# A change to a kernel

A Trainium2 kernel in Tile for eight cores. Each change is traced through the code before it is run; then its result is given, and at the end why.

## The inputs

From the reference program:

~~~python
D_MODEL = 1024
BATCH = 1
SEQ = 512
DEPTH = 1
HEAD_DIM = 64
BRANCH_WIDTH = D_MODEL // 2
N_BRANCHES = 4
Q_BLOCK = 128
FOX_HEADS = BRANCH_WIDTH // HEAD_DIM
LRU_BLOCKS = 8
LRU_BLOCK_DIM = BRANCH_WIDTH // LRU_BLOCKS
CONV_WIDTH = 4
LRU_C = 8.0
NSA_HEADS = BRANCH_WIDTH // HEAD_DIM
NSA_KV_HEADS = 2
NSA_GROUP = NSA_HEADS // NSA_KV_HEADS
NSA_KV_WIDTH = NSA_KV_HEADS * HEAD_DIM
CMP_BLOCK = 32
CMP_STRIDE = 16
CMP_HIDDEN = 2 * HEAD_DIM
SLC_BLOCK = 64
SLC_TOPK = 16
SLC_LOCAL = 2
SLC_FORCE_SCORE = 1e6
WINDOW = 512
SG_CHUNK = 128
SG_GROUPS = 8
SG_GROUP_DIM = BRANCH_WIDTH // SG_GROUPS
NORM_EPS = 1e-6
NEG_INF = -1e30
kernel_name = "hybrid_fox_rglru_nsa_sgmlp_block"
~~~

The reference program's inputs, by name, type and shape, before any split over the cores:

~~~text
x: bfloat16 [1, 512, 1024]
norm_g: bfloat16 [1, 1024]
w_in: bfloat16 [1, 1024, 10528]
b_forget: bfloat16 [1, 8]
qn_a: bfloat16 [1, 64]
kn_a: bfloat16 [1, 64]
conv_w: bfloat16 [1, 4, 512]
conv_b: bfloat16 [1, 512]
w_rg_a: bfloat16 [1, 8, 64, 64]
b_rg_a: bfloat16 [1, 512]
w_rg_x: bfloat16 [1, 8, 64, 64]
b_rg_x: bfloat16 [1, 512]
lru_lambda: bfloat16 [1, 512]
qn_c: bfloat16 [1, 64]
kn_c: bfloat16 [1, 64]
cmp_pos: bfloat16 [1, 32, 64]
cmp_k_w1: bfloat16 [1, 2048, 128]
cmp_k_w2: bfloat16 [1, 128, 64]
cmp_v_w1: bfloat16 [1, 2048, 128]
cmp_v_w2: bfloat16 [1, 128, 64]
ln_v_g: bfloat16 [1, 512]
w_spatial: bfloat16 [1, 8, 128, 128]
b_spatial: bfloat16 [1, 8, 128]
w_branch: bfloat16 [1, 4, 512, 1024]
w_out: bfloat16 [1, 1024, 1024]
~~~

## The kernel

This version passes the check below. Lines that stand in the diff are not repeated here, as marked.

~~~python
from concourse import mybir, bass
G = [list(range(8))]
ALL = ("core_a", "core_b", "hbm")
BF = mybir.dt.bfloat16
F32 = mybir.dt.float32
ACT = mybir.ActivationFunctionType
OP = mybir.AluOpType
AX = mybir.AxisListType
EPS = 1e-6
NEG = -1e30
C = dict(qa=0, ka=512, va=1024, fa=1536, ga=1544, xb=2056, gb=2568, qc=3080, kcc=3592, vcc=3720,
         ksc=3848, vsc=3976, kwc=4104, vwc=4232, gate=4360, gc=4384, ud=4896, vd=5408, gd=5920, mg=6432)
def input_shard_spec():
    return {
        "b_forget": (None, ALL),
        "conv_w": (None, None, ALL),
        "conv_b": (None, ALL),
        "w_rg_a": (None, ALL, None, None),
        "b_rg_a": (None, ALL),
        "w_rg_x": (None, ALL, None, None),
        "b_rg_x": (None, ALL),
        "lru_lambda": (None, ALL),
        "ln_v_g": (None, ALL),
        "w_spatial": (None, ALL, None, None),
        "b_spatial": (None, ALL, None),
        "w_branch": (None, None, None, ALL),
    }
def kernel(tc, ins, outs):
    nc = tc.nc
    out = outs[0]
    act = nc.scalar.activation
    V, P, PE = nc.vector, nc.gpsimd, nc.tensor
    LNEXP, EXPTANH, GELU = "natural_log_exp_and_others", "exp_and_others", "gelu_and_others"
    from contextlib import ExitStack
    with ExitStack() as es:
        ET = mybir.EngineType
        first = tc.manual_schedule(engines={ET.Activation, ET.DVE, ET.Pool, ET.PE})
# ... lines 38 to 46 stand in the diff
        def Z(name="z"):
            return zp.tile([128, 512], F32, name="z")
        aset = nc.scalar.preload_act_table_set
# ... lines 50 to 58 stand in the diff
        grp = pid // 4
        wv = ins["w_in"][0].rearrange("(k p) c -> p k c", p=128)
        def seg(tile, off, name, idx=None):
            base = C[name]
            src = wv[:, :, base:base + 512] if idx is None else wv[:, :, base:base + 128]
            i = pid if idx is None else idx
            nc.sync.dma_start(out=tile[:, :, off:off + 64], in_=src[:, :, bass.ds(i * 64, 64)])
        wB = T([128, 8, 128], BF, "wB"); seg(wB, 0, "ka"); seg(wB, 64, "ksc", idx=grp)
        wA = T([128, 8, 128], BF, "wA"); seg(wA, 0, "qa"); seg(wA, 64, "qc")
        wF = T([128, 8, 64], BF, "wF"); seg(wF, 0, "kwc", idx=grp)
        wK = T([128, 8, 260], BF, "wK")
        wg32 = T([128, 8, 32], BF, "wg32")
# ... lines 71 to 79 stand in the diff
            nc.sync.dma_start(out=w1[64 * h:64 * h + 64], in_=ins[w][0].rearrange("(s d) h -> d s h", d=64)[:, bass.ds(q4 * 8, 8), :])
# ... lines 81 to 86 stand in the diff
            t = T([128, 8, 128], BF, f"wM{n}")
            b = C["mg"] + n * 1024
            nc.sync.dma_start(out=t[:], in_=wv[:, :, b:b + 1024][:, :, bass.ds(pid * 128, 128)])
            wM.append(t)
        wb = T([128, 4, 4, 128], BF, "wb")
        nc.sync.dma_start(out=wb[:].rearrange("p n j c -> p n (j c)"),
                          in_=ins["w_branch"][0].rearrange("n (p j) c -> p n (j c)", j=4))
        half = pid % 2
        wo = T([128, 8, 512], BF, "wo")
        wov = ins["w_out"][0].rearrange("(k p) c -> p k c", p=128)
        nc.sync.dma_start(out=wo[:], in_=wov[:, :, bass.ds(half * 512, 512)])
        xsl = T([128, 512], BF, "xsl")
        nc.sync.dma_start(out=xsl[:], in_=ins["x"][0][bass.ds((pid // 2) * 128, 128), bass.ds(half * 512, 512)])
        ones1 = T([1, 128], BF, "ones1")
        V.memset(ones1[:], 1.0)
        zer = T([128, 512], BF, "zer")
        V.memset(zer[:], 0.0)
        ident = T([128, 128], BF, "ident")
        P.memset(ident[:], 1.0)
        P.affine_select(out=ident[:], in_=ident[:], pattern=[[-1, 128]], compare_op=OP.is_equal, fill=0.0,
                        base=0, channel_multiplier=1)
        c_eps = T([128, 1], F32, "c_eps")
        V.memset(c_eps[:], EPS)
        c_one = T([128, 1], F32, "c_one")
# ... lines 111 to 118 stand in the diff
        P.memset(bones[64:128, 64:128], 1.0 / 64)
        col = lambda ap: ap.rearrange("(p o) -> p o", o=1)
        ld = P.dma_start
        g4 = T([128, 2], BF, "g4")
        ld(out=g4[0:64, 1:2], in_=col(ins["kn_a"][0]))
        ld(out=g4[64:128, 1:2], in_=col(ins["kn_c"][0]))
        ld(out=g4[0:64, 0:1], in_=col(ins["qn_a"][0]))
        ld(out=g4[64:128, 0:1], in_=col(ins["qn_c"][0]))
        gain = T([128, 2], F32, "gain")
# ... lines 128 to 146 stand in the diff
            V.scalar_tensor_tensor(out=sq[:, t, :], in0=xs[:, t, :], scalar=1.0, in1=xs[:, t, :], op0=OP.mult, op1=OP.mult,
                                   accum_out=ss[:, t:t + 1])
# ... lines 149 to 205 stand in the diff
                        base=0, channel_multiplier=1)
        tri = T([128, 512], BF, "tri")
        P.memset(tri[:], 1.0)
        P.affine_select(out=tri[:], in_=tri[:], pattern=[[1, 512]], compare_op=OP.is_ge, fill=0.0,
                        base=0, channel_multiplier=-1)
        bfg = T([128, 1], BF, "bfg")
        ld(out=bfg[:], in_=ins["b_forget"][0:1, 0:1].broadcast_to([128, 1]))
        lam = T([64, 1], BF, "lam")
        ld(out=lam[:], in_=col(ins["lru_lambda"][0]))
        cw = T([64, 5], BF, "cw")
        ld(out=cw[:, 0:4], in_=ins["conv_w"][0].rearrange("j c -> c j"))
        ld(out=cw[:, 4:5], in_=col(ins["conv_b"][0]))
        brg = T([128, 1], BF, "brg")
        ld(out=brg[0:64, :], in_=col(ins["b_rg_a"][0]))
        ld(out=brg[64:128, :], in_=col(ins["b_rg_x"][0]))
        wrg = T([64, 128], BF, "wrg")
        ld(out=wrg[:, 0:64], in_=ins["w_rg_a"][0, 0])
        ld(out=wrg[:, 64:128], in_=ins["w_rg_x"][0, 0])
        w2 = T([128, 128], BF, "w2")
        ld(out=w2[:, 0:64], in_=ins["cmp_k_w2"][0])
        ld(out=w2[:, 64:128], in_=ins["cmp_v_w2"][0])
        wsp = T([128, 128], BF, "wsp")
        ld(out=wsp[:], in_=ins["w_spatial"][0, 0])
        bsp = T([1, 128], BF, "bsp")
        ld(out=bsp[:], in_=ins["b_spatial"][0, 0:1, :])
        lng = T([128, 64], BF, "lng")
# ... lines 232 to 238 stand in the diff
        cm01 = T([128, 4, 32], F32, "cm01")
        P.memset(cm01[:], 1.0)
        P.affine_select(out=cm01[:], in_=cm01[:], pattern=[[128, 4], [-16, 32]], compare_op=OP.is_ge, fill=0.0,
                        base=-31, channel_multiplier=1)
        cmneg = T([128, 4, 32], F32, "cmneg")
# ... lines 244 to 261 stand in the diff
            ps, pm = z
            rr = rot.tile([128, 512], F32, name="rr")
            act(rr[lo:], pm[lo:], ACT.Ln, bias=c_eps[lo:])
            act(rr[lo:], rr[lo:], ACT.Exp, scale=-0.5)
            V.scalar_tensor_tensor(out=dst[lo:, :], in0=ps[lo:, :], scalar=gain[lo:, gi:gi + 1], in1=rr[lo:, :],
                                   op0=OP.mult, op1=OP.mult)
# ... lines 268 to 292 stand in the diff
        V.scalar_tensor_tensor(out=nx[:], in0=xf[:], scalar=-1.0, in1=xf[:], op0=OP.mult, op1=OP.min)
        lk = T([64, 4], F32, "lk")
        V.tensor_scalar_mul(lk[:, 0:1], lam[:], -1.0)
        V.tensor_tensor(out=lk[:, 1:2], in0=lk[:, 0:1], in1=lam[:], op=OP.min)
        act(lk[:, 1:2], lk[:, 1:2], ACT.Exp)
        act(lk[:, 1:2], lk[:, 1:2], ACT.Ln, bias=c_one[0:64, :])
        V.scalar_tensor_tensor(out=lk[:, 2:3], in0=lk[:, 0:1], scalar=0.0, in1=lk[:, 1:2], op0=OP.max, op1=OP.add)
        V.tensor_scalar_mul(lk[:, 3:4], lk[:, 2:3], -4.0)
        act(nx[:], nx[:], ACT.Exp)
        act(nx[:], nx[:], ACT.Ln, bias=c_one[:])
        gt = T([128, 4, 3], F32, "gt")
        act(gt[:], fg[:, :, 1:4], ACT.Exp, scale=-1.0)
# ... lines 305 to 326 stand in the diff
        aset(GELU)
        gv = T([128, 4, 64], F32, "gv")
        act(gv[:], vdz[:], ACT.Gelu)
        bst = T([128, 4, 6], F32, "bst")
        for t in range(4):
            V.bn_stats(out=bst[:, t, :], in_=gv[:, t, :])
        bsta = T([128, 8, 24], F32, "bsta")
# ... lines 334 to 339 stand in the diff
        gu = T([128, 512], BF, "gu")
# ... lines 341 to 354 stand in the diff
            act(th[:], ps[:], ACT.Tanh, scale=0.5)
            o = T([128, 512], BF, name)
# ... lines 357 to 451 stand in the diff
        V.tensor_copy(bst2[:].rearrange("p t (r s) -> p t r s", s=6), bv)
        for t in range(4):
            V.bn_aggr(out=mv[:, t, :], in_=bst2[:, t, :])
# ... lines 455 to 491 stand in the diff
        kcT = T([128, 32], BF, "kcT")
        V.memset(kcT[:], 0.0)
# ... lines 494 to 556 stand in the diff
            cc.wait_inc(cc.sems[0], 16, acquire=[mT[:]])
        fp = Z()
        for k in range(8):
            PE.matmul(fp[:], lhsT=mT[:, k, :], rhs=wo[:, k, :], start=(k == 0), stop=(k == 7))
        fin = T([128, 512], BF, "fin")
        V.scalar_tensor_tensor(out=fin[:], in0=fp[:], scalar=0.5, in1=xsl[:], op0=OP.mult, op1=OP.add)
        fall = T([128, 8, 512], BF, "fall")
        with tc.collective(replica_groups=G, shared_outs=[fall[:]], sems=1) as cc:
            cc.remote_dma_broadcast_einops(fall[:], fin[:], remote_sem=cc.sems[0], repeat="R p f -> S p R f")
            cc.wait_inc(cc.sems[0], 16, acquire=[fall[:]])
        ov = out[0].rearrange("(t p) c -> p t c", p=128)
        fv = fall[:].rearrange("p (t h) c -> p t (h c)", h=2)
        for h in range(2):
            (nc.sync if h else nc.scalar).dma_start(out=ov[:, 2 * h:2 * h + 2, :], in_=fv[:, 2 * h:2 * h + 2, :])
~~~

## The check

Each version is built for the chip and then run in the instruction-level simulator with its race detector on. The run must end, and the outputs must be finite and agree with the reference within bounds. A version can fail by a data race, a semaphore race, a deadlock, NaN or inf, wrong values, a read of memory that it has not written, or a refusal by the build. The simulator fills memory that was never written with NaN and refuses most reads of bytes that still belong to an earlier tile. Tile gives a tile its slot at its first write; tiles of one tag take their slots in the order in which the code first writes them, while other ready work may be reordered; a deadlock over slots is found when the kernel is built.

## Change 1, to the kernel above

~~~diff
--- before.py
+++ after.py
@@ -38,9 +38,9 @@
         first.__enter__()
         pool = es.enter_context(tc.sbuf_pool(name="sb", bufs=1))
         rot = es.enter_context(tc.sbuf_pool(name="rot", bufs=2))
-        zp = es.enter_context(tc.psum_pool(name="zp", bufs=4))
+        zp = es.enter_context(tc.psum_pool(name="zp", bufs=3))
         sp = es.enter_context(tc.psum_pool(name="sp", bufs=2))
-        tp = es.enter_context(tc.psum_pool(name="tp", bufs=1))
+        tp = es.enter_context(tc.psum_pool(name="tp", bufs=2))
         yp = es.enter_context(tc.psum_pool(name="yp", bufs=1))
         def T(shape, dt, name):
             return pool.tile(shape, dt, name=name)
@@ -50,9 +50,8 @@
         xs = T([128, 4, 1024], BF, "xs")
         xv = ins["x"][0].rearrange("(t p) d -> p t d", p=128)
         aset(LNEXP)
-        gB = T([128, 1024], BF, "gB")
-        gR = T([1, 1024], BF, "gR")
-        nc.sync.dma_start(out=gR[:], in_=ins["norm_g"][0:1, :])
+        gR = T([8, 128], BF, "gR")
+        nc.sync.dma_start(out=gR[:], in_=ins["norm_g"][0].rearrange("(k d) -> k d", d=128))
         for t in range(4):
             nc.sync.dma_start(out=xs[:, t, :], in_=xv[:, t, :])
         pid = nc.sync.partition_id()
@@ -71,9 +70,7 @@
         seg(wK, 0, "va"); seg(wK, 64, "vsc", idx=grp); seg(wK, 128, "vwc", idx=grp); seg(wK, 192, "vd")
         nc.sync.dma_start(out=wg32[:, :, 0:8], in_=wv[:, :, C["fa"]:C["fa"] + 8])
         nc.sync.dma_start(out=wg32[:, :, 8:32], in_=wv[:, :, C["gate"]:C["gate"] + 24])
-        wE = T([128, 8, 128], BF, "wE"); seg(wE, 0, "xb"); seg(wE, 64, "ud")
         wG = T([128, 8, 128], BF, "wG"); seg(wG, 0, "kcc", idx=grp); seg(wG, 64, "vcc", idx=grp)
-        wD = T([128, 8, 128], BF, "wD"); seg(wD, 0, "gb"); seg(wD, 64, "gd")
         q4 = pid % 4
         w1 = T([128, 8, 128], BF, "w1")
         for h, w in enumerate(("cmp_k_w1", "cmp_v_w1")):
@@ -81,6 +78,8 @@
         posT = T([128, 8], BF, "posT")
         for h in range(2):
             nc.sync.dma_start(out=posT[64 * h:64 * h + 64, :], in_=ins["cmp_pos"][0].rearrange("s d -> d s")[:, bass.ds(q4 * 8, 8)])
+        wE = T([128, 8, 128], BF, "wE"); seg(wE, 0, "xb"); seg(wE, 64, "ud")
+        wD = T([128, 8, 128], BF, "wD"); seg(wD, 0, "gb"); seg(wD, 64, "gd")
         wC = T([128, 8, 128], BF, "wC"); seg(wC, 0, "ga"); seg(wC, 64, "gc")
         wM = []
         for n in range(4):
@@ -111,8 +110,8 @@
         V.memset(c_one[:], 1.0)
         c_tiny = T([128, 1], F32, "c_tiny")
         V.memset(c_tiny[:], 1e-35)
-        ones2 = T([2, 128], BF, "ones2")
-        V.memset(ones2[:], 1.0)
+        ones3 = T([3, 128], BF, "ones3")
+        V.memset(ones3[:], 1.0)
         bones = T([128, 128], BF, "bones")
         P.memset(bones[:], 0.0)
         P.memset(bones[0:64, 0:64], 1.0 / 64)
@@ -128,19 +127,18 @@
         warm = zp.tile([128, 512], F32, name="z")
         for i in range(4):
             PE.matmul(warm[:], lhsT=zer[:, 0:128], rhs=zer[:], start=True, stop=True)
-        for h in range(2):
-            gp = sp.tile([128, 512], F32, name="s")
-            PE.matmul(gp[:], lhsT=ones1[:], rhs=gR[:, 512 * h:512 * h + 512], start=True, stop=True)
-            V.tensor_copy(gB[:, 512 * h:512 * h + 512], gp[:])
-        for i in range(4):
+        for i in range(3):
             PE.matmul(warm[:], lhsT=zer[:, 0:128], rhs=zer[:], start=True, stop=True)
+        gp = sp.tile([128, 8], BF, name="s")
+        PE.transpose(gp[:], gR[:], ident[0:8, 0:8])
+        gT = T([128, 8], BF, "gT")
+        V.tensor_copy(gT[:], gp[:])
         xnT = T([128, 8, 512], BF, "xnT")
         ss = T([128, 4], F32, "ss")
         rs = T([128, 4], F32, "rs")
-        xg = T([128, 4, 1024], BF, "xg")
         xn = T([128, 4, 1024], BF, "xn")
         sq = T([128, 4, 1024], BF, "sq")
-        zB, zA, zF = Z(), Z(), Z()
+        zB, zA, zF = warm, Z(), Z()
         def ss_act(t):
             act(sq[:, t, :], xs[:, t, :], ACT.Square, accum_out=ss[:, t:t + 1])
         def ss_dve(t):
@@ -149,57 +147,55 @@
         def rstd(a, b):
             act(rs[:, a:b], ss[:, a:b], ACT.Ln, scale=1.0 / 1024, bias=c_eps[:])
             act(rs[:, a:b], rs[:, a:b], ACT.Exp, scale=-0.5)
-        def mulg(e, t):
-            e.tensor_mul(xg[:, t, :], xs[:, t, :], gB[:])
         def scale(t):
-            V.tensor_scalar_mul(xn[:, t, :], xg[:, t, :], rs[:, t:t + 1])
+            V.tensor_scalar_mul(xn[:, t, :], xs[:, t, :], rs[:, t:t + 1])
+        def warmup(n, m=128):
+            for _ in range(n):
+                PE.matmul(dummy[:, 0:m], lhsT=zer[:, 0:128], rhs=zer[:, 0:m], start=True, stop=True)
         xps = {}
         def trans(t):
-            xp = (sp if t % 2 else tp).tile([128, 8, 128], BF, name="s" if t % 2 else "pT")
+            xp = tp.tile([128, 8, 128], BF, name="pT")
             for k in range(8):
                 PE.transpose(xp[:, k, :], xn[:, t, k * 128:(k + 1) * 128], ident[:])
             xps[t] = xp
-        def xcopy(t, e):
-            if e is V:
-                V.tensor_copy(xnT[:, :, t * 128:(t + 1) * 128], xps[t][:])
-            else:
-                nc.scalar.copy(xnT[:, :, t * 128:(t + 1) * 128], xps[t][:])
+        def xcopy(t):
+            V.tensor_tensor(out=xnT[:, :, t * 128:(t + 1) * 128], in0=xps[t][:], in1=gT[:].unsqueeze(2).to_broadcast([128, 8, 128]),
+                            op=OP.mult)
         def baf(t):
             for ps, w, lo in ((zB, wB, 0), (zA, wA, 0), (zF, wF, 64)):
                 for k in range(8):
                     PE.matmul(ps[lo:, 128 * t:128 * t + 128], lhsT=w[:, k, :], rhs=xnT[:, k, 128 * t:128 * t + 128],
                               start=(k == 0), stop=(k == 7), skip_group_check=True)
+        dummy = sp.tile([128, 512], F32, name="s")
         ss_act(0)
-        mulg(V, 0)
-        mulg(P, 1)
         rstd(0, 1)
-        ss_act(1)
         scale(0)
         ss_dve(2)
+        ss_act(1)
+        rstd(1, 2)
+        warmup(8)
         trans(0)
-        rstd(1, 2)
-        xcopy(0, V)
-        mulg(V, 2)
+        xcopy(0)
         scale(1)
+        warmup(8)
         trans(1)
         baf(0)
         ss_act(3)
-        mulg(P, 3)
         rstd(2, 4)
-        xcopy(1, V)
+        xcopy(1)
         scale(2)
         trans(2)
         baf(1)
         scale(3)
-        xcopy(2, V)
         trans(3)
+        xcopy(2)
         baf(2)
-        xcopy(3, V)
+        xcopy(3)
         baf(3)
         V.tensor_scalar_mul(gain[:, 0:1], g4[:, 0:1], 0.125)
         V.tensor_copy(gain[:, 1:2], g4[:, 1:2])
         first.__exit__(None, None, None)
-        es.enter_context(tc.manual_schedule(engines={ET.Activation}))
+        es.enter_context(tc.manual_schedule(engines={ET.Activation, ET.PE}))
         maskn = T([128, 128], BF, "maskn")
         P.memset(maskn[:], 0.0)
         P.affine_select(out=maskn[:], in_=maskn[:], pattern=[[-1, 128]], compare_op=OP.is_ge, fill=NEG,
@@ -232,7 +228,7 @@
         ld(out=lng[:], in_=ins["ln_v_g"][0:1, :].broadcast_to([128, 64]))
         onesr = T([1, 64], BF, "onesr")
         V.memset(onesr[:], 1.0)
-        rowm = T([2, 1], F32, "rowm")
+        rowm = T([3, 1], F32, "rowm")
         P.memset(rowm[:], 0.0)
         P.affine_select(out=rowm[:], in_=rowm[:], pattern=[[0, 1]], compare_op=OP.not_equal, fill=-1.0,
                         base=-1, channel_multiplier=1)
@@ -244,18 +240,15 @@
         P.memset(cmneg[:], 0.0)
         P.affine_select(out=cmneg[:], in_=cmneg[:], pattern=[[128, 4], [-16, 32]], compare_op=OP.is_ge, fill=NEG,
                         base=-31, channel_multiplier=1)
-        def ztile(w, m=128, off=0, split=1):
-            ps = Z()
-            n = 512 // split
-            for c in range(split):
-                for k in range(8):
-                    PE.matmul(ps[off:off + m, c * n:c * n + n], lhsT=w[:, k, 0:m], rhs=xnT[:, k, c * n:c * n + n],
-                              start=(k == 0), stop=(k == 7), skip_group_check=True)
+        def ztile(w, ps=None):
+            ps = Z() if ps is None else ps
+            for k in range(8):
+                PE.matmul(ps[:], lhsT=w[:, k, :], rhs=xnT[:, k, :], start=(k == 0), stop=(k == 7))
             return ps
         def qk1(ps, lo):
             s2 = rot.tile([128, 512], BF, name="s2")
             act(s2[lo:], ps[lo:], ACT.Square)
-            pm = Z()
+            pm = tp.tile([128, 512], F32, name="pT")
             PE.matmul(pm[lo:], lhsT=bones[lo:, lo:], rhs=s2[lo:], start=True, stop=True)
             return ps, pm
         def qk2(z, gi, lo, dst):
@@ -268,25 +261,37 @@
         kT = T([128, 512], BF, "kT")
         qT = T([128, 512], BF, "qT")
         kwT = T([128, 512], BF, "kwT")
-        z1 = qk1(zB, 0)
-        z2 = qk1(zA, 0)
-        qk2(z1, 1, 0, kT)
-        z3 = qk1(zF, 64)
-        qk2(z2, 0, 0, qT)
-        qk2(z3, 1, 64, kwT)
         pidv = nc.vector.partition_id()
-        V.tensor_copy(wK[:, :, 256:260],
-                      wg32[:].rearrange("p k (s h) -> p k s h", h=8)[:, :, :, bass.ds(pidv, 1)].rearrange("p k s o -> p k (s o)"))
         vtok = T([128, 4, 192], BF, "vtok")
         vdz = T([128, 4, 64], F32, "vdz")
         fg = T([128, 4, 4], F32, "fg")
-        for t in range(4):
-            ps = Z()
+        V.tensor_copy(wK[:, :, 256:260],
+                      wg32[:].rearrange("p k (s h) -> p k s h", h=8)[:, :, :, bass.ds(pidv, 1)].rearrange("p k s o -> p k (s o)"))
+        def ktile(t):
+            ps = sp.tile([128, 512], F32, name="s")
             for k in range(8):
                 PE.matmul(ps[:, 0:260], lhsT=xnT[:, k, t * 128:(t + 1) * 128], rhs=wK[:, k, :], start=(k == 0), stop=(k == 7))
             V.tensor_copy(fg[:, t, :], ps[:, 256:260])
+            V.tensor_copy(vdz[:, t, :], ps[:, 192:256])
             V.tensor_copy(vtok[:, t, :], ps[:, 0:192])
-            V.tensor_copy(vdz[:, t, :], ps[:, 192:256])
+        z1 = qk1(zB, 0)
+        z2 = qk1(zA, 0)
+        ktile(0)
+        qk2(z1, 1, 0, kT)
+        z3 = qk1(zF, 64)
+        ktile(1)
+        qk2(z2, 0, 0, qT)
+        ktile(2)
+        qk2(z3, 1, 64, kwT)
+        ktile(3)
+        zg = ztile(wG)
+        tb = T([128, 8, 31], BF, "tb")
+        q4v = pidv % 4
+        zgs = T([128, 33 * 16], BF, "zgs")
+        V.memset(zgs[:, 512:528], 0.0)
+        V.tensor_copy(zgs[:, 0:512], zg[:])
+        V.tensor_tensor(out=tb[:], in0=zgs[:, bass.ds(q4v * 8, 496)].rearrange("p (j s) -> p s j", s=16)[:, 0:8, :],
+                        in1=posT[:].unsqueeze(2).to_broadcast([128, 8, 31]), op=OP.add)
         xf = T([128, 4], F32, "xf")
         V.tensor_scalar_add(xf[:], fg[:, :, 0], bfg[:])
         nx = T([128, 4], F32, "nx")
@@ -305,22 +310,11 @@
         nls = T([128, 4], F32, "nls")
         V.scalar_tensor_tensor(out=nls[:], in0=xf[:], scalar=0.0, in1=nx[:], op0=OP.min, op1=OP.subtract)
         V.tensor_scalar_mul(nls[:], nls[:], -1.0)
-        lsw = T([128, 2, 4, 2], BF, "lsw")
+        lsw = T([128, 4, 3], BF, "lsw")
         hi = T([128, 4], BF, "hi")
         V.tensor_copy(hi[:], nls[:])
-        V.tensor_copy(lsw[:, 0, :, :], hi[:].unsqueeze(2).to_broadcast([128, 4, 2]))
-        lo_ = T([128, 4], F32, "lo_")
-        V.tensor_sub(lo_[:], nls[:], hi[:])
-        V.tensor_copy(lsw[:, 1, :, :], lo_[:].unsqueeze(2).to_broadcast([128, 4, 2]))
-        cps = Z()
-        for i in range(2):
-            for j in range(4):
-                PE.matmul(cps[0:2, 128 * j:512], lhsT=lsw[:, i, j, :], rhs=tri[:, 0:512 - 128 * j],
-                          start=(i == 0 and j == 0), stop=True, skip_group_check=True)
-        chi = T([2, 512], BF, "chi")
-        V.tensor_copy(chi[:], cps[0:2, :])
-        caug = T([2, 512], BF, "caug")
-        V.scalar_tensor_tensor(out=caug[:], in0=chi[:], scalar=rowm[:], in1=cps[0:2, :], op0=OP.mult, op1=OP.add)
+        V.tensor_copy(lsw[:, :, 0:2], hi[:].unsqueeze(2).to_broadcast([128, 4, 2]))
+        V.tensor_tensor(out=lsw[:, :, 2], in0=nls[:], in1=hi[:], op=OP.subtract)
         V.tensor_scalar_add(gt[:], gt[:], 1.0)
         V.reciprocal(gt[:], gt[:])
         pe_ = ztile(wE)
@@ -334,6 +328,25 @@
         with tc.collective(replica_groups=G, shared_outs=[bsta[:]], sems=1) as cc:
             cc.remote_dma_broadcast_einops(bsta[:], bst[:].rearrange("p t s -> p (t s)"), remote_sem=cc.sems[0], repeat="R p f -> S p R f")
             cc.wait_inc(cc.sems[0], 16, acquire=[bsta[:]])
+        hh = sp.tile([128, 512], F32, name="s")
+        for s in range(8):
+            for (h, a) in ((0, 0), (1, 64)):
+                PE.matmul(hh[:, 32 * h:32 * h + 31], lhsT=w1[a:a + 64, s, :], rhs=tb[a:a + 64, s, :], start=(s == 0 and h == 0),
+                          stop=True, skip_group_check=True)
+        hpart = T([128, 2, 31], F32, "hpart")
+        V.tensor_copy(hpart[:], hh[:, 0:64].rearrange("p (a j) -> p a j", a=2)[:, :, 0:31])
+        hall = T([128, 8, 62], F32, "hall")
+        with tc.collective(replica_groups=G, shared_outs=[hall[:]], sems=1) as cc:
+            cc.remote_dma_broadcast_einops(hall[:], hpart[:].rearrange("p a j -> p (a j)"), remote_sem=cc.sems[0], repeat="R p f -> S p R f")
+            cc.wait_inc(cc.sems[0], 16, acquire=[hall[:]])
+        cps = sp.tile([128, 512], F32, name="s")
+        for j in range(4):
+            PE.matmul(cps[0:3, 128 * j:512], lhsT=lsw[:, j, :], rhs=tri[:, 0:512 - 128 * j],
+                      start=(j == 0), stop=True, skip_group_check=True)
+        chi = T([3, 512], BF, "chi")
+        V.tensor_copy(chi[:], cps[0:3, :])
+        caug = T([3, 512], BF, "caug")
+        V.scalar_tensor_tensor(out=caug[:], in0=chi[:], scalar=rowm[:], in1=cps[0:3, :], op0=OP.mult, op1=OP.add)
         xbp = T([64, 515], BF, "xbp")
         V.memset(xbp[:, 0:3], 0.0)
         V.tensor_copy(xbp[:, 3:515], pe_[0:64, :])
@@ -341,14 +354,11 @@
         act(gu[64:128, :], pe_[64:128, :], ACT.Gelu)
         cwf = T([64, 5], F32, "cwf")
         V.tensor_copy(cwf[:], cw[:])
-        xc = T([64, 512], BF, "xc")
         cd = T([64, 4, 64], BF, "cd")
         for j in range(4):
             P.tensor_scalar_mul(cd[:, j, :], ident[0:64, 0:64], cwf[:, j:j + 1])
-        cvp = Z()
-        for j in range(4):
-            PE.matmul(cvp[0:64, :], lhsT=cd[:, j, :], rhs=xbp[:, j:j + 512], start=(j == 0), stop=(j == 3))
-        V.tensor_scalar_add(xc[:], cvp[0:64, :], cwf[:, 4:5])
+        bh = T([128, 1], F32, "bh")
+        V.tensor_scalar_mul(bh[:], brg[:], 0.5)
         def silu2(w, name):
             ps = ztile(w)
             th = rot.tile([128, 512], F32, name="th")
@@ -357,95 +367,112 @@
             V.scalar_tensor_tensor(out=o[:], in0=th[:], scalar=1.0, in1=ps[:], op0=OP.add, op1=OP.mult)
             return o
         sD = silu2(wD, "sD")
+        gd2 = T([128, 512], BF, "gd2")
+        P.tensor_mul(gd2[64:128, :], gu[64:128, :], sD[64:128, :])
+        cvp = sp.tile([128, 512], F32, name="s")
+        for j in range(4):
+            PE.matmul(cvp[0:64, :], lhsT=cd[:, j, :], rhs=xbp[:, j:j + 512], start=(j == 0), stop=(j == 3))
+        xc = T([64, 512], BF, "xc")
+        V.tensor_scalar_add(xc[:], cvp[0:64, :], cwf[:, 4:5])
+        sC = silu2(wC, "sC")
         pr = Z()
         PE.matmul(pr[:], lhsT=wrg[:], rhs=xc[:], start=True, stop=True)
-        bh = T([128, 1], F32, "bh")
-        V.tensor_scalar_mul(bh[:], brg[:], 0.5)
         thr = T([64, 512], F32, "thr")
-        thi = T([64, 512], F32, "thi")
+        thi = T([64, 512], BF, "thi")
         act(thr[:], pr[0:64, :], ACT.Tanh, scale=0.5, bias=bh[0:64, :])
         act(thi[:], pr[64:128, :], ACT.Tanh, scale=0.5, bias=bh[64:128, :])
         tl = T([64, 512], F32, "tl")
         act(tl[:], thr[:], ACT.Tanh, scale=lk[:, 3:4], bias=lk[:, 3:4])
-        aset(LNEXP)
-        la = T([64, 512], F32, "la")
-        act(la[:], thr[:], ACT.Exp, scale=lk[:, 3:4], bias=lk[:, 3:4])
-        a2 = T([64, 512], F32, "a2")
-        P.tensor_mul(a2[:], la[:], la[:])
-        P.tensor_scalar(a2[:], a2[:], 1.0, -1.0, OP.add, OP.mult)
-        P.tensor_mul(a2[:], a2[:], tl[:])
-        zg = ztile(wG)
-        tb = T([128, 8, 31], BF, "tb")
-        q4v = pidv % 4
-        zgs = T([128, 33 * 16], BF, "zgs")
-        V.memset(zgs[:, 512:528], 0.0)
-        V.tensor_copy(zgs[:, 0:512], zg[:])
-        V.tensor_tensor(out=tb[:], in0=zgs[:, bass.ds(q4v * 8, 496)].rearrange("p (j s) -> p s j", s=16)[:, 0:8, :],
-                        in1=posT[:].unsqueeze(2).to_broadcast([128, 8, 31]), op=OP.add)
-        hk, hv = Z(), Z()
-        for s in range(8):
-            for (h, a) in ((hk, 0), (hv, 64)):
-                PE.matmul(h[:, 0:31], lhsT=w1[a:a + 64, s, :], rhs=tb[a:a + 64, s, :], start=(s == 0), stop=(s == 7))
-        hpart = T([128, 62], F32, "hpart")
-        V.tensor_copy(hpart[:, 0:31], hk[:, 0:31])
-        V.tensor_copy(hpart[:, 31:62], hv[:, 0:31])
-        hall = T([128, 8, 62], F32, "hall")
-        with tc.collective(replica_groups=G, shared_outs=[hall[:]], sems=1) as cc:
-            cc.remote_dma_broadcast_einops(hall[:], hpart[:], remote_sem=cc.sems[0], repeat="R p f -> S p R f")
-            cc.wait_inc(cc.sems[0], 16, acquire=[hall[:]])
-        hx = T([128, 2, 31], F32, "hx")
-        he = T([128, 2, 31], F32, "he")
-        V.tensor_reduce(out=hx[:].rearrange("p a j -> p (a j)"), in_=hall[:, bass.ds((pidv // 4) * 4, 4), :].rearrange("p r f -> p f r"),
-                        axis=AX.X, op=OP.add)
         yac_ = yp.tile([128, 512], F32, name="yac_")
-        ya = yc = yac_
         for h in range(2):
             PE.matmul(yac_[64 * h:64 * h + 64, :], lhsT=zer[0:1, 0:64], rhs=zer[0:1, :], start=True, stop=True, skip_group_check=True)
-        def attn(kT_, r0, v0, i, gate, y):
+        steps = [("a", 3), ("a", 2), ("a", 1), ("a", 0), ("s", 3), ("w", 3), ("s", 2), ("w", 2), ("s", 1), ("w", 1), ("s", 0), ("w", 0)]
+        sk = dict(a=(kT, 0, 0, None), s=(kT, 64, 64, 1), w=(kwT, 64, 128, 2))
+        S, ST, PB, PT = {}, {}, {}, {}
+        def qk(x):
+            kind, i = steps[x]
+            kt, r0, v0, g = sk[kind]
             n = 128 * (i + 1)
-            ro = r0
             s = sp.tile([128, 512], F32, name="s")
             PE.matmul(s[:, n - 128:n], lhsT=ident[:], rhs=maskn[:], start=True, stop=False, skip_group_check=True)
-            PE.matmul(s[:, 0:n], lhsT=qT[r0:r0 + 64, 128 * i:n], rhs=kT_[r0:r0 + 64, 0:n], start=False, stop=True, skip_group_check=True)
-            if gate is None:
-                PE.matmul(s[:, 0:n], lhsT=ones2[:], rhs=caug[:, 0:n], start=False, stop=True, skip_group_check=True)
+            PE.matmul(s[:, 0:n], lhsT=qT[r0:r0 + 64, 128 * i:n], rhs=kt[r0:r0 + 64, 0:n], start=False, stop=True, skip_group_check=True)
+            if g is None:
+                PE.matmul(s[:, 0:n], lhsT=ones3[:], rhs=caug[:, 0:n], start=False, stop=True, skip_group_check=True)
             st = rot.tile([128, 4], F32, name="st", bufs=4)
             V.tensor_reduce(out=st[:, 0:1], in_=s[:, 0:n], axis=AX.X, op=OP.max, negate=True)
+            S[x], ST[x] = s, st
+        def ex(x):
+            kind, i = steps[x]
+            g = sk[kind][3]
+            n = 128 * (i + 1)
+            s, st = S[x], ST[x]
             p = rot.tile([128, 512], BF, name="p", bufs=3)
             act(p[:, 0:n], s[:, 0:n], ACT.Exp, bias=st[:, 0:1], accum_out=st[:, 1:2])
             V.reciprocal(st[:, 2:3], st[:, 1:2])
-            if gate is not None:
-                V.tensor_scalar(p[:, 0:n], p[:, 0:n], st[:, 2:3], gate, OP.mult, OP.mult)
+            if g is not None:
+                V.tensor_scalar(p[:, 0:n], p[:, 0:n], st[:, 2:3], gt[:, i, g:g + 1], OP.mult, OP.mult)
             else:
                 V.tensor_scalar_mul(p[:, 0:n], p[:, 0:n], st[:, 2:3])
+            PB[x] = p
+        def tr(x, e):
+            i = steps[x][1]
             pp = tp.tile([128, 4, 128], BF, name="pT")
             for j in range(i + 1):
-                PE.transpose(pp[:, j, :], p[:, 128 * j:128 * j + 128], ident[:])
+                PE.transpose(pp[:, j, :], PB[x][:, 128 * j:128 * j + 128], ident[:])
             pt = rot.tile([128, 4, 128], BF, name="pt", bufs=3)
-            V.tensor_copy(pt[:, 0:i + 1, :], pp[:, 0:i + 1, :])
+            if e is V:
+                V.tensor_copy(pt[:, 0:i + 1, :], pp[:, 0:i + 1, :])
+            else:
+                nc.scalar.copy(pt[:, 0:i + 1, :], pp[:, 0:i + 1, :])
+            PT[x] = pt
+        def pv(x):
+            kind, i = steps[x]
+            _, ro, v0, _ = sk[kind]
             for j in range(i + 1):
-                PE.matmul(y[ro:ro + 64, 128 * i:n], lhsT=vtok[:, j, v0:v0 + 64], rhs=pt[:, j, :],
+                PE.matmul(yac_[ro:ro + 64, 128 * i:128 * i + 128], lhsT=vtok[:, j, v0:v0 + 64], rhs=PT[x][:, j, :],
                           start=False, stop=True, skip_group_check=True)
-        attn(kT, 0, 0, 3, None, ya)
-        attn(kT, 0, 0, 2, None, ya)
-        act(a2[:], a2[:], ACT.Ln, bias=c_tiny[0:64, :])
-        act(a2[:], a2[:], ACT.Exp, scale=0.5)
-        V.scalar_tensor_tensor(out=thi[:], in0=thi[:], scalar=1.0, in1=xc[:], op0=OP.add, op1=OP.mult)
-        V.scalar_tensor_tensor(out=thi[:], in0=thi[:], scalar=0.5, in1=a2[:], op0=OP.mult, op1=OP.mult)
-        hb = T([64, 512], F32, "hb")
-        V.tensor_tensor_scan(out=hb[:], data0=la[:], data1=thi[:], initial=0.0, op0=OP.mult, op1=OP.add)
+        yac = T([128, 512], BF, "yac")
         ybd = T([128, 512], BF, "ybd")
-        V.scalar_tensor_tensor(out=ybd[0:64, :], in0=hb[:], scalar=0.5, in1=sD[0:64, :], op0=OP.mult, op1=OP.mult)
         yall = [T([128, 4, 512], BF, f"yall{n}") for n in range(4)]
         def gather(n, src):
             with tc.collective(replica_groups=G, shared_outs=[yall[n][:]], sems=1) as cc:
                 cc.remote_dma_broadcast_einops(yall[n][:], src, remote_sem=cc.sems[0], repeat="R (a j) f -> S (R a) j f", sizes={"j": 4})
                 cc.wait_inc(cc.sems[0], 16, acquire=[yall[n][:]])
+        aset(LNEXP)
+        qk(0)
+        qk(1)
+        la = T([64, 512], F32, "la")
+        act(la[:], thr[:], ACT.Exp, scale=lk[:, 3:4], bias=lk[:, 3:4])
+        a2 = T([64, 512], F32, "a2")
+        V.scalar_tensor_tensor(out=a2[:], in0=la[:], scalar=-1.0, in1=la[:], op0=OP.mult, op1=OP.mult)
+        V.scalar_tensor_tensor(out=a2[:], in0=a2[:], scalar=-1.0, in1=tl[:], op0=OP.add, op1=OP.mult)
+        hx = T([128, 62], F32, "hx")
+        he = T([128, 62], F32, "he")
+        V.tensor_reduce(out=hx[:], in_=hall[:, bass.ds((pidv // 4) * 4, 4), :].rearrange("p r f -> p f r"), axis=AX.X, op=OP.add)
+        act(he[:], hx[:], ACT.Exp, scale=-1.0)
+        V.tensor_scalar_add(he[:], he[:], 1.0)
+        V.reciprocal(he[:], he[:])
+        hs = T([128, 62], BF, "hs")
+        V.tensor_mul(hs[:], hx[:], he[:])
+        ex(0)
+        kc = Z()
+        PE.matmul(kc[64:128, 0:31], lhsT=w2[:, 0:64], rhs=hs[:, 0:31], start=True, stop=True, skip_group_check=True)
+        vc = Z()
+        PE.matmul(vc[0:31, 0:64], lhsT=hs[:, 31:62], rhs=w2[:, 64:128], start=True, stop=True)
+        kcz = T([128, 32], F32, "kcz")
+        V.tensor_copy(kcz[64:128, 0:31], kc[64:128, 0:31])
+        kc2 = T([128, 32], BF, "kc2")
+        V.tensor_mul(kc2[64:128, 0:31], kcz[64:128, 0:31], kcz[64:128, 0:31])
+        vcs = T([32, 64], BF, "vcs")
+        V.tensor_copy(vcs[0:31, :], vc[0:31, 0:64])
+        act(a2[:], a2[:], ACT.Ln, bias=c_tiny[0:64, :])
+        act(a2[:], a2[:], ACT.Exp, scale=0.5)
+        V.scalar_tensor_tensor(out=thi[:], in0=thi[:], scalar=1.0, in1=xc[:], op0=OP.add, op1=OP.mult)
+        V.scalar_tensor_tensor(out=a2[:], in0=thi[:], scalar=0.5, in1=a2[:], op0=OP.mult, op1=OP.mult)
+        hb = T([64, 512], F32, "hb")
+        V.tensor_tensor_scan(out=hb[:], data0=la[:], data1=a2[:], initial=0.0, op0=OP.mult, op1=OP.add)
+        V.scalar_tensor_tensor(out=ybd[0:64, :], in0=hb[:], scalar=0.5, in1=sD[0:64, :], op0=OP.mult, op1=OP.mult)
         gather(1, ybd[0:64, :])
-        wtp = tp.tile([128, 128], BF, name="pT")
-        PE.transpose(wtp[:], wsp[:], ident[:])
-        wT = T([128, 128], BF, "wT")
-        V.tensor_tensor(out=wT[:], in0=wtp[:], in1=tri[:, 0:128], op=OP.mult)
         mv = T([128, 4, 2], F32, "mv")
         bv = bsta[:].rearrange("p r (t s) -> p t r s", s=6)
         bst2 = T([128, 4, 48], F32, "bst2")
@@ -455,37 +482,11 @@
         ri = T([128, 4], F32, "ri")
         act(ri[:], mv[:, :, 1], ACT.Ln, bias=c_eps[:])
         act(ri[:], ri[:], ACT.Exp, scale=-0.5)
-        vn = T([128, 4, 64], BF, "vn")
-        for t in range(4):
-            V.tensor_scalar(gv[:, t, :], gv[:, t, :], mv[:, t, 0:1], ri[:, t:t + 1], OP.subtract, OP.mult)
-        V.tensor_tensor(out=vn[:], in0=gv[:], in1=lng[:].unsqueeze(1).to_broadcast([128, 4, 64]), op=OP.mult)
-        mx = Z()
-        PE.matmul(mx[64:128, :], lhsT=onesr[:], rhs=bsp[:].unsqueeze(1).to_broadcast([1, 4, 128]), start=True, stop=True, skip_group_check=True)
-        for t in range(4):
-            PE.matmul(mx[64:128, 128 * t:128 * t + 128], lhsT=vn[:, t, :], rhs=wT[:], start=False, stop=True, skip_group_check=True)
-        yd = T([128, 512], F32, "yd")
-        V.tensor_tensor(out=yd[64:128, :], in0=mx[64:128, :], in1=gu[64:128, :], op=OP.mult)
-        V.scalar_tensor_tensor(out=ybd[64:128, :], in0=yd[64:128, :], scalar=0.5, in1=sD[64:128, :], op0=OP.mult, op1=OP.mult)
-        gather(3, ybd[64:128, :])
-        act(he[:], hx[:], ACT.Exp, scale=-1.0)
-        V.tensor_scalar_add(he[:], he[:], 1.0)
-        V.reciprocal(he[:], he[:])
-        hs = T([128, 2, 31], BF, "hs")
-        V.tensor_mul(hs[:], hx[:], he[:])
-        kc = Z()
-        PE.matmul(kc[64:128, 0:31], lhsT=w2[:, 0:64], rhs=hs[:, 0, :], start=True, stop=True)
-        kcz = T([128, 32], F32, "kcz")
-        V.tensor_copy(kcz[64:128, 0:31], kc[64:128, 0:31])
-        kc2 = T([128, 32], BF, "kc2")
-        V.tensor_mul(kc2[64:128, 0:31], kcz[64:128, 0:31], kcz[64:128, 0:31])
-        vc = Z()
-        PE.matmul(vc[0:31, 0:64], lhsT=hs[:, 1, :], rhs=w2[:, 64:128], start=True, stop=True)
-        vcs = T([32, 64], BF, "vcs")
-        V.tensor_copy(vcs[0:31, :], vc[0:31, 0:64])
         km = Z()
         PE.matmul(km[64:128, 0:31], lhsT=bones[64:128, 64:128], rhs=kc2[64:128, 0:31], start=True, stop=True)
-        attn(kT, 0, 0, 1, None, ya)
-        attn(kT, 0, 0, 0, None, ya)
+        tr(0, V)
+        qk(2)
+        ex(1)
         kr = T([128, 32], F32, "kr")
         act(kr[64:128, 0:31], km[64:128, 0:31], ACT.Ln, bias=c_eps[64:128])
         act(kr[64:128, 0:31], kr[64:128, 0:31], ACT.Exp, scale=-0.5)
@@ -494,63 +495,128 @@
         V.scalar_tensor_tensor(out=kcT[64:128, 0:31], in0=kcz[64:128, 0:31], scalar=gain[64:128, 1:2], in1=kr[64:128, 0:31],
                                op0=OP.mult, op1=OP.mult)
         aset(EXPTANH)
-        sC = silu2(wC, "sC")
-        yac = T([128, 512], BF, "yac")
-        V.scalar_tensor_tensor(out=yac[0:64, :], in0=ya[0:64, :], scalar=0.5, in1=sC[0:64, :], op0=OP.mult, op1=OP.mult)
-        gather(0, yac[0:64, :])
-        for i in (3, 2):
-            attn(kT, 64, 64, i, gt[:, i, 1:2], yc)
-            attn(kwT, 64, 128, i, gt[:, i, 2:3], yc)
-        sc = sp.tile([128, 4, 128], F32, name="s")
+        wtp = tp.tile([128, 128], BF, name="pT")
+        PE.transpose(wtp[:], wsp[:], ident[:])
+        wT = T([128, 128], BF, "wT")
+        V.tensor_tensor(out=wT[:], in0=wtp[:], in1=tri[:, 0:128], op=OP.mult)
+        vn = T([128, 4, 64], BF, "vn")
+        for t in range(4):
+            V.tensor_scalar(gv[:, t, :], gv[:, t, :], mv[:, t, 0:1], ri[:, t:t + 1], OP.subtract, OP.mult)
+        P.tensor_tensor(out=vn[:], in0=gv[:], in1=lng[:].unsqueeze(1).to_broadcast([128, 4, 64]), op=OP.mult)
+        thm = {}
+        mord = (1, 3, 0, 2)
+        zm = {}
+        def mhalf(n, h):
+            if h == 0:
+                zm[n] = Z()
+            for k in range(4 * h, 4 * h + 4):
+                PE.matmul(zm[n][:], lhsT=wM[n][:, k, :], rhs=xnT[:, k, :], start=(k == 0), stop=(k == 7))
+            if h == 1:
+                t = T([128, 512], BF, f"thm{n}")
+                act(t[:], zm[n][:], ACT.Tanh, scale=0.5)
+                thm[n] = t
+        mhalf(1, 0)
+        tr(1, V)
+        pv(0)
+        qk(3)
+        mhalf(1, 1)
+        ex(2)
+        mx = Z()
+        PE.matmul(mx[64:128, :], lhsT=onesr[:], rhs=bsp[:].unsqueeze(1).to_broadcast([1, 4, 128]), start=True, stop=True, skip_group_check=True)
+        for t in range(4):
+            PE.matmul(mx[64:128, 128 * t:128 * t + 128], lhsT=vn[:, t, :], rhs=wT[:], start=False, stop=True, skip_group_check=True)
+        V.scalar_tensor_tensor(out=ybd[64:128, :], in0=mx[64:128, :], scalar=0.5, in1=gd2[64:128, :], op0=OP.mult, op1=OP.mult)
+        gather(3, ybd[64:128, :])
+        tr(2, nc.scalar)
+        pv(1)
+        qk(4)
+        ex(3)
+        mhalf(3, 0)
+        tr(3, nc.scalar)
+        pv(2)
+        qk(5)
+        ex(4)
+        sc = Z()
         for i in range(4):
-            PE.matmul(sc[:, i, 0:32], lhsT=qT[64:128, 128 * i:128 * i + 128], rhs=kcT[64:128, :], start=True, stop=True)
+            PE.matmul(sc[:, 32 * i:32 * i + 32], lhsT=qT[64:128, 128 * i:128 * i + 128], rhs=kcT[64:128, :], start=True, stop=True,
+                      skip_group_check=True)
         scm = T([128, 4, 32], F32, "scm")
-        V.tensor_tensor(out=scm[:], in0=sc[:, :, 0:32], in1=cmneg[:], op=OP.add)
+        V.tensor_tensor(out=scm[:], in0=sc[:, 0:128].rearrange("p (i c) -> p i c", i=4), in1=cmneg[:], op=OP.add)
         cst = T([128, 2, 4], F32, "cst")
         V.tensor_reduce(out=cst[:, 0, :], in_=scm[:], axis=AX.X, op=OP.max)
-        V.tensor_tensor(out=scm[:], in0=scm[:], in1=cst[:, 0, :].unsqueeze(2).to_broadcast([128, 4, 32]), op=OP.subtract)
+        P.tensor_tensor(out=scm[:], in0=scm[:], in1=cst[:, 0, :].unsqueeze(2).to_broadcast([128, 4, 32]), op=OP.subtract)
+        pv(3)
+        V.scalar_tensor_tensor(out=yac[0:64, :], in0=yac_[0:64, :], scalar=0.5, in1=sC[0:64, :], op0=OP.mult, op1=OP.mult)
+        gather(0, yac[0:64, :])
+        mhalf(3, 1)
+        tr(4, nc.scalar)
+        qk(6)
+        ex(5)
         act(scm[:], scm[:], ACT.Exp)
-        V.tensor_mul(scm[:], scm[:], cm01[:])
+        P.tensor_mul(scm[:], scm[:], cm01[:])
         V.tensor_reduce(out=cst[:, 1, :], in_=scm[:], axis=AX.X, op=OP.add)
         V.tensor_scalar_max(cst[:, 1, :], cst[:, 1, :], 1e-30)
         V.reciprocal(cst[:, 1, :], cst[:, 1, :])
         V.tensor_mul(cst[:, 1, :], cst[:, 1, :], gt[:, :, 0])
         pc = T([128, 4, 32], BF, "pc")
         V.tensor_tensor(out=pc[:], in0=scm[:], in1=cst[:, 1, :].unsqueeze(2).to_broadcast([128, 4, 32]), op=OP.mult)
-        pcp = tp.tile([32, 4, 128], BF, name="pT")
+        mhalf(0, 0)
+        tr(5, nc.scalar)
+        pv(4)
+        qk(7)
+        ex(6)
+        mhalf(0, 1)
+        tr(6, nc.scalar)
+        pv(5)
+        qk(8)
+        ex(7)
+        pcp = Z()
+        pcpb = pcp[:].bitcast(BF)
         for i in range(4):
-            PE.transpose(pcp[:, i, :], pc[:, i, :], ident[:])
+            PE.transpose(pcpb[0:32, 128 * i:128 * i + 128], pc[:, i, :], ident[:])
         pcT = T([32, 512], BF, "pcT")
-        V.tensor_copy(pcT[:], pcp[:].rearrange("p a b -> p (a b)"))
-        PE.matmul(yc[64:128, :], lhsT=vcs[0:31, :], rhs=pcT[0:31, :], start=False, stop=True, skip_group_check=True)
-        for i in (1, 0):
-            attn(kT, 64, 64, i, gt[:, i, 1:2], yc)
-            attn(kwT, 64, 128, i, gt[:, i, 2:3], yc)
-        V.scalar_tensor_tensor(out=yac[64:128, :], in0=yc[64:128, :], scalar=0.5, in1=sC[64:128, :], op0=OP.mult, op1=OP.mult)
-        gather(2, yac[64:128, :])
-        thm = {}
-        for n in (1, 3, 0, 2):
-            ps = ztile(wM[n])
-            t = T([128, 512], BF, f"thm{n}")
-            act(t[:], ps[:], ACT.Tanh, scale=0.5)
-            thm[n] = t
-        macc = None
-        for n in (1, 3, 0, 2):
+        V.tensor_copy(pcT[:], pcpb[0:32, 0:512])
+        tr(7, nc.scalar)
+        pv(6)
+        qk(9)
+        ex(8)
+        mhalf(2, 0)
+        PE.matmul(yac_[64:128, :], lhsT=vcs[0:31, :], rhs=pcT[0:31, :], start=False, stop=True, skip_group_check=True)
+        tr(8, nc.scalar)
+        pv(7)
+        qk(10)
+        ex(9)
+        mhalf(2, 1)
+        tr(9, nc.scalar)
+        pv(8)
+        qk(11)
+        ex(10)
+        mm = {}
+        def proj(n):
             ps = Z()
             for j in range(4):
                 PE.matmul(ps[:], lhsT=wb[:, n, j, :], rhs=yall[n][:, j, :], start=(j == 0), stop=(j == 3))
-            m = rot.tile([128, 512], F32, name="m", bufs=4)
+            m = rot.tile([128, 512], BF, name="m", bufs=4)
             V.scalar_tensor_tensor(out=m[:], in0=thm[n][:], scalar=1.0, in1=ps[:], op0=OP.add, op1=OP.mult)
-            if macc is not None and n != 2:
-                m2 = rot.tile([128, 512], F32, name="m", bufs=4)
-                V.tensor_add(m2[:], macc[:], m[:])
-                m = m2
-            if n != 2:
-                macc = m
+            mm[n] = m
+        proj(1)
+        tr(10, nc.scalar)
+        pv(9)
+        ex(11)
+        proj(3)
+        tr(11, nc.scalar)
+        pv(10)
+        pv(11)
+        V.scalar_tensor_tensor(out=yac[64:128, :], in0=yac_[64:128, :], scalar=0.5, in1=sC[64:128, :], op0=OP.mult, op1=OP.mult)
+        gather(2, yac[64:128, :])
+        V.tensor_add(mm[1][:], mm[1][:], mm[3][:])
+        proj(0)
+        V.tensor_add(mm[1][:], mm[1][:], mm[0][:])
+        proj(2)
         mfin = T([128, 4, 2, 128], BF, "mfin")
-        mr, ma = m[:].rearrange("p (s t) -> p s t", t=128), macc[:].rearrange("p (s t) -> p s t", t=128)
-        V.tensor_add(mfin[:, :, 0, :], ma, mr)
-        V.tensor_copy(mfin[:, :, 1, :], mfin[:, :, 0, :])
+        mr, ma = mm[2][:].rearrange("p (s t) -> p s t", t=128), mm[1][:].rearrange("p (s t) -> p s t", t=128)
+        for h in range(2):
+            V.tensor_add(mfin[:, :, h, :], ma, mr)
         mT = T([128, 8, 128], BF, "mT")
         with tc.collective(replica_groups=G, shared_outs=[mT[:]], sems=1) as cc:
             cc.remote_dma_broadcast_einops(mT[:], mfin[:].rearrange("p s h t -> p (s h) t"), remote_sem=cc.sems[0], rearrange="R p S t -> S p R t")
~~~

### Trace

1. The diff in order:
   - Pools: zp 4→3, tp 1→2; sp stays 2, yp 1.
   - `gR` becomes [8,128], `gB` goes, and wE/wD loads move later. `ones2`→`ones3`.
   - `gp` is a bf16 transpose, copied to `gT`. `xg` goes, `zB = warm`, and xcopy multiplies by `gT`. `dummy` is a new sp tile.
   - PE joins the second manual schedule. `rowm` is [3,1]. ztile loses its split, qk1's `pm` moves to tag pT, and ktile moves to sp.
   - zg/tb move earlier. `lsw` is [128,4,3].
   - `hh` replaces hk/hv in one sp tile, and `cps` becomes an sp tile.
   - `gd2` is new and `thi` is bf16. Attention is split into qk/ex/tr/pv; mhalf, `pcp` in tag z, bf16 `m` and proj follow.

2. PSUM space: 3 + 2 + 2 + 1 = 8 banks of 2 KiB, exactly the core's eight. `xp` [128,8,128] bf16 is 2048 bytes per partition, one bank. In SBUF, xg (8 KiB) and gB (2 KiB) disappear, so growth is no concern.

3. Norm gain. `gR` row k holds g[128k..128k+127]; its transpose gives `gT[p,k]` = g[128k+p]. The xcopy broadcast over the last axis matches xnT[p,k,token]. The transpose output is bf16 like its input, and V reads only one PSUM operand (`xps[t]`). `ident` is written by Pool before use. Values hold.

4. Does the first phase lock on slots? tag pT: trans(0) and trans(1) take the two slots. trans(2) needs xcopy(0) and trans(3) needs xcopy(1); DVE issues xcopy(1), scale(2), scale(3), xcopy(2), so neither waits on a later item. Tag z: warm, zA and zF fill three slots. On tag s, gp and then dummy fit.

5. zB reuses a bank the warm matmuls wrote. Each baf(t) runs its eight k to the end before another start in that bank, so the bits cleared at t=1 belong to finished columns. All are PE writes with 128-row operands.

6. Does the second phase lock? pm1 and pm2 take the pT slots. pm3 waits for `act(rr[lo:], pm[lo:], ACT.Ln` of z1, which precedes Square of zF on Activation. z slots: zg takes zB's, released by qk2(z1); pe_ and sD follow. sC takes zg's slot after the zgs copy, and pr takes pe_'s. All releases come from instructions earlier in the text.

7. Forget bias. lsw columns are hi, hi, lo. rowm is 0 except −1 at partition 1. caug rows are bf16(cps0), cps1 − chi1 and cps2, and ones3 sums them to the cumulative value. `start=(j == 0)` covers columns 0..511 and later j add from 128j. Correct.

8. The merged hidden sums. The removed code had `hk, hv = Z(), Z()`, one bank each. The new code is `hh = sp.tile([128, 512], F32, name="s")` with `PE.matmul(hh[:, 32 * h:32 * h + 31], lhsT=w1[a:a + 64, s, :], rhs=tb[a:a + 64, s, :], start=(s == 0 and h == 0)`.
   - Accumulation: s=0,h=0 clears the bits of the whole bank on all four quadrants. s=0,h=1 finds them clear at columns 32..62 and overwrites. s=1 to s=7 add. The numbers would be right if the writes were ordered.
   - Ordering: h=0 contracts partitions 0..63, row tile 0, and h=1 contracts 64..127, row tile 64. Both have 128 output columns of the array, so both write partitions 0..127 of the same bank.
   - Is that pair ordered? The Trainium skill's PSUM page states that different row tiles may not access one bank at the same time, that software must synchronise them, and that such writes in one bank × quadrant raise `PSUM_COLLISION` at four or more fp32 columns. Here there are 31 columns.
   - The TensorE page says tiles in distinct row groups run concurrently, starting about 4 ns apart. In-order completion on PE therefore does not keep their writes apart.
   - Tile gives two TensorE instructions queue order only; its safety excludes just this case. No wait lies between s=0,h=0 and s=0,h=1, nor at s=3 (columns 0..30 against 32..62), nor at s=7. All sixteen alternate. The suspicion stands: a bank conflict.

9. Other banks shared by row tiles? In qk, ident is a 128-row operand, then a 64-row one at r0; for kind "a", r0 is 0 and ones3 also starts at row 0, so the row groups overlap. In mx, onesr starts at row 0, followed by full-height vn. sc uses only rows 64..127. cvp uses only rows 0..63. pv is full height and vcs starts at row 0. Only hh alternates disjoint row halves.

10. Attention slots. qk(2) needs s of step 0, read by ex(0), which is earlier; qk(11) needs ex(9), also earlier. p has 3 buffers: ex(3) needs tr(0). pt has 3: tr(6) needs pv(3), done before it. st has 4: qk(4) needs ex(0). For z, zm3 spans sc, then zm0 takes mx's slot after V reads mx. No cycle.

11. LRU: `(-la²-1)*tl` equals the old −(1+la²)·tl. bf16 thi and m lose some precision, but outputs are bf16. gd2 is written by Pool on 64:128 from SBUF gu and sD, before ybd reads it. pcpb pairs are even-length unit-step runs; pcT's copy reads only 32 written partitions. hs[:, 31:62] matches the hpart order (a j). mm tiles use four buffers for four projections.

12. Weighing: arithmetic, slot order and new operands trace clean. The single fault is hh, two row tiles of TensorE writing one bank with nothing ordering them, and it occurs on every schedule since PE order there is fixed. The residual doubt is whether the detector models concurrency between row tiles. The forecast is a PSUM bank conflict reported at the hh matmuls.

Verdict before the run: it fails with a data race (chance of passing: 30 in 100).

### Result

The version failed with a data race.

~~~text
concourse.bass_interp.WorkerRaceCondition: Worker process crashed during simulation: 1 (exit code 1), 2 (exit code 1), 3 (exit code 1), 4 (exit code 1), 5 (exit code 1), 6 (exit code 1), 7 (exit code 1), 8 (exit code 1)
Worker 1 raised bass_rust.PsumBankConflict: PSUM bank conflict (core 0): PE WRITE(s_576) and the earlier PE WRITE(s_576) both use PSUM bank 3, partitions 0-31, and nothing orders them: the earlier instruction is PE instruction #408 and engine PE is only synchronized with PE instructions through #390. PSUM collision: two Tensor Engine matmuls from different row tiles (stationary operands at SBUF partitions 0 and 64, tiling mode 64x128) write the same PSUM bank quadrant (partitions 0-127 and 0-127) without ordering. The PE array runs different row tiles of one tiling mode concurrently; on trn2 t [cut]
Prior Instruction I-577 :  PE Matmult wait:S[DVE_88]>=50 out=[dt.float32@s_576_set:[[512, 128], [1, 31]]] in=[dt.bfloat16@tb_523_set:[[248, 64], [1, 31]], dt.bfloat16@w1_143_set:[[1024, 64], [1, 128]]] start_tensor_calc=True stop_tensor_calc=True tile_size=(64, 128) tile_position=(0, 0) ldweights=False  layer=timed_kernel
Current Instruction I-578 :  PE Matmult out=[dt.float32@s_576_set+32:[[512, 128], [1, 31]]] in=[dt.bfloat16@tb_523_set+15872:[[248, 64], [1, 31]], dt.bfloat16@w1_143_set+65536:[[1024, 64], [1, 128]]] start_tensor_calc=False stop_tensor_calc=True tile_size=(64, 128) tile_position=(64, 0) ldweights=False  layer=timed_kernel
Prior Instruction Traceback:
File "kernel.py", line 334, in kernel
PE.matmul(hh[:, 32 * h:32 * h + 31], lhsT=w1[a:a + 64, s, :], rhs=tb[a:a + 64, s, :], start=(s == 0 and h == 0),
~~~

## Trying a fix

Step 8 found this. I-577 and I-578 are its s=0 pair: columns 0..30 and 32..62 of `hh`, both named s_576 in bank 3, with tile_position (0, 0) and (64, 0). The message is cut. A repair must give each row half its own bank.

~~~diff
--- before.py
+++ after.py
@@ -329,11 +329,12 @@
             cc.remote_dma_broadcast_einops(bsta[:], bst[:].rearrange("p t s -> p (t s)"), remote_sem=cc.sems[0], repeat="R p f -> S p R f")
             cc.wait_inc(cc.sems[0], 16, acquire=[bsta[:]])
-        hh = sp.tile([128, 512], F32, name="s")
+        hk = sp.tile([128, 512], F32, name="s")
+        hv = sp.tile([128, 512], F32, name="s")
         for s in range(8):
-            for (h, a) in ((0, 0), (1, 64)):
-                PE.matmul(hh[:, 32 * h:32 * h + 31], lhsT=w1[a:a + 64, s, :], rhs=tb[a:a + 64, s, :], start=(s == 0 and h == 0),
-                          stop=True, skip_group_check=True)
+            for (h, a) in ((hk, 0), (hv, 64)):
+                PE.matmul(h[:, 0:31], lhsT=w1[a:a + 64, s, :], rhs=tb[a:a + 64, s, :], start=(s == 0), stop=(s == 7))
         hpart = T([128, 2, 31], F32, "hpart")
-        V.tensor_copy(hpart[:], hh[:, 0:64].rearrange("p (a j) -> p a j", a=2)[:, :, 0:31])
+        V.tensor_copy(hpart[:, 0, :], hk[:, 0:31])
+        V.tensor_copy(hpart[:, 1, :], hv[:, 0:31])
         hall = T([128, 8, 62], F32, "hall")
         with tc.collective(replica_groups=G, shared_outs=[hall[:]], sems=1) as cc:
~~~

Each bank now receives matmuls of one row tile only, and each accumulates eight terms. Both tiles fit the two slots of tag s, so PSUM stays at eight banks. `cps` and `cvp` wait for the two `hpart` copies, which need nothing later, so no slot deadlock is expected. The stop at `hh` may have hidden a later race or a precision miss from bf16 `thi` and `m`; that is the main doubt. Chance of passing: 80 in 100.

The patched version passed the check.

The run confirms that two tiles of tag s close the conflict, that no slot deadlock results and that the doubted bf16 `thi` and `m` stay within bounds; the patched version was not run on a chip. It cures the fault: the two row tiles still alternate, now in separate banks. The sentence before the patch that a repair must give each row half its own bank is too strict, since a wait that orders the two row tiles' writes would satisfy the rule as well. Given up are the merged `hh`, its single copy to `hpart`, and the free s slot that `cps` could take while `hh` was live. The printed code shows no other place to mend.

## Why change 1 failed

The Trainium skill's PSUM page gives the deciding rule: different row tiles may not write one PSUM bank at the same time, and software must order them. Disjoint columns do not help, and neither does the queue order that Tile leaves between two TensorE instructions. Before the change, `hk, hv = Z(), Z()` protected these lines, since two live tiles never share a bank.

A chip would be harmed: the PSUM page records error 1004 for such writes at four or more fp32 columns, and these have 31 (this kernel on a chip: not run).

The trace in hindsight. Step 8 decided it: it set the `hh` slices against the removed `hk, hv = Z(), Z()`, placed the operands in row tiles 0 and 64, and found no wait between the alternating writes. Step 9's "Only hh alternates disjoint row halves" holds against the printed matmuls. Step 12's doubt, whether the detector models concurrent row tiles, is settled: it does. The z slots of step 6 are the same in the patched version, which adds a tile to tag s only.

To carry over. When a change packs two PSUM accumulators into one tile to save a bank, check the start partitions and the tiling mode of the matmuls: matmuls from disjoint row tiles of one tiling mode into one bank quadrant need an ordering or separate banks, even with disjoint columns and one issuing engine.
